# A change to a kernel

A Trainium2 kernel in Tile. Each change is traced through the code before it is run; then its result is given, and at the end why.

## The inputs

From the reference program:

~~~python
D_MODEL = 1024
BATCH = 1
SEQ = 512
DEPTH = 2
MIX_WIDTH = D_MODEL // 2
N_BRANCH = 3
NORM_EPS = 1e-6
SGU_GROUPS = 4
SGU_CHUNK = 128
SGU_WIDTH = MIX_WIDTH
SGU_GROUP_DIM = SGU_WIDTH // SGU_GROUPS
SWA_HEADS = 8
SWA_KV_HEADS = 2
SWA_HEAD_DIM = MIX_WIDTH // SWA_HEADS
SWA_GROUP = SWA_HEADS // SWA_KV_HEADS
WINDOW = 128
ROPE_THETA = 500000.0
ROPE_DIM = SWA_HEAD_DIM // 4
DN_HEADS = 4
DN_HEAD_DIM = MIX_WIDTH // DN_HEADS
DN_CONV = 4
DN_CHUNK = 64
D_FF = ((8 * D_MODEL // 3 + 255) // 256) * 256
IN_WIDTHS = (SGU_WIDTH, SGU_WIDTH,
             SWA_HEADS * SWA_HEAD_DIM, SWA_KV_HEADS * SWA_HEAD_DIM, SWA_KV_HEADS * SWA_HEAD_DIM,
             3 * MIX_WIDTH, MIX_WIDTH, DN_HEADS, DN_HEADS,
             N_BRANCH * D_MODEL)
IN_COLS = sum(IN_WIDTHS)
kernel_name = 'hybrid_gated_parallel_mixers'
_first_inputs = setup_inputs
~~~

The reference program's inputs, by name, type and shape:

~~~text
x: float32 [1, 512, 1024]
positions: int32 [1, 512]
attn_norm: float32 [2, 1024]
w_in: float32 [2, 1024, 6920]
sgu_ln_g: float32 [2, 512]
sgu_ln_b: float32 [2, 512]
sgu_w: float32 [2, 4, 128, 128]
sgu_b: float32 [2, 4, 128]
attn_sinks: float32 [2, 8]
dn_conv_w: float32 [2, 4, 1536]
dn_a_log: float32 [2, 4]
dn_dt_bias: float32 [2, 4]
dn_norm: float32 [2, 128]
w_branch: float32 [2, 3, 512, 1024]
w_out: float32 [2, 1024, 1024]
ffn_norm: float32 [2, 1024]
w_gate_up: float32 [2, 1024, 5632]
w_down: float32 [2, 2816, 1024]
final_norm: float32 [1024]
~~~

## The kernel

This version passes the check below. Parts that the changes do not touch are left out, as marked.

~~~python
import math
from contextlib import ExitStack, nullcontext
import numpy as np
import concourse.bass as bass
import concourse.tile as tile
from concourse import mybir
from concourse._compat import with_exitstack
F32 = mybir.dt.float32
F32R = mybir.dt.float32r
I32 = mybir.dt.int32
AF = mybir.ActivationFunctionType
ALU = mybir.AluOpType
PE = mybir.EngineType.PE
AX = mybir.AxisListType
P = 128
T = 512
NCH = T // P
D = 1024
KT = D // P
DEPTH = 2
FF = 2816
KF = FF // P
EPS = 1e-6
HEAD_PERM = [0, 4, 1, 5, 2, 6, 3, 7]
LEVELS = [16, 32]
CI_QKV, CI_U, CI_Q, CI_V, CI_Z, CI_G = 0, 12, 16, 20, 24, 28
N_CI = 52
PAGES = {"kv": 2, "aq": 4, "fm": 12, "zg": 4, "gv": 4, "ax": 8, "la": 8, "kd": 4, "gt": 4}
BANKS = {"pa": 2, "pd": 2}
N_ROT = 5
PRIO = 6000
def f32_bits(v, bits):
    m, e = math.frexp(v)
    return math.ldexp(round(m * (1 << bits)), e - bits)
class Issue:
    def __init__(self):
        self.now = 0.0
        self.events = {}
        self.streams = []
    def spawn(self, rank, gen, delay=0.0):
        self.streams.append([rank, len(self.streams), gen, self.now + delay, None])
        self.streams.sort(key=lambda s: s[:2])
    def set(self, name, delay=0.0):
        self.events[name] = self.now + delay
    def run(self):
# ... lines 46 to 71 left out
def hybrid_kernel(ctx, tc, x0, pos, wi, wkv, wb, wo, wg, wd, gn, convw, lngb, sguw, sgub,
                  sinks, alog, dtb, dnn, out, depth=DEPTH, dbg=None):
    nc = tc.nc
    PSUM = bass.MemoryType.PSUM
    dbg = dbg or {}
    const = ctx.enter_context(tc.tile_pool(name="const", bufs=1))
    lay = ctx.enter_context(tc.tile_pool(name="lay", bufs=1))
    base = ctx.enter_context(tc.tile_pool(name="base", bufs=1))
    wst = ctx.enter_context(tc.tile_pool(name="wst", bufs=3))
    psum = ctx.enter_context(tc.tile_pool(name="psum", bufs=4, space=PSUM))
    dram = ctx.enter_context(tc.tile_pool(name="dram", bufs=1, space=bass.MemoryType.DRAM))
    uid = [0]
    def nm(s):
        uid[0] += 1
        return f"{s}_{uid[0]}"
    pools = {}
    def pg(tag, name, shape=(P, T), dt=F32):
        return pools["mix"].tile(list(shape), dt, tag=tag, name=nm(name), bufs=PAGES[tag])
    def rot(name):
        return base.tile([P, T], F32, tag="rot", name=nm(name), bufs=N_ROT)
    def mm_bank():
        return psum.tile([P, 512], F32, tag="mm", name=nm("mm"))
    def bank(tag):
        return psum.tile([P, 512], F32, tag=tag, name=nm(tag), bufs=BANKS[tag])
    def cst(shape, name, dt=F32):
        return const.tile(shape, dt, name=name, tag=name)
    def wload(src, n=1024, ahead=True):
        st = wst.tile([P, 1024], F32, tag="st", name=nm("st"), bufs=2)
        hi = wst.tile([P, 1024], F32R, tag="wh", name=nm("wh"))
        lo = wst.tile([P, 1024], F32R, tag="wl", name=nm("wl"))
        with tc.high_priority() if ahead else nullcontext():
            nc.sync.dma_start(st[:, :n], src)
            nc.scalar.copy(hi[:, :n], st[:, :n])
            nc.vector.tensor_tensor(lo[:, :n], st[:, :n], hi[:, :n].bitcast(F32), ALU.subtract)
        return hi, lo
    xp = tc.tile_pool(name="x0", bufs=1, reuse_waits="tile")
# ... lines 108 to 111 left out
    for k in range(KT):
        if k % 2 == 0 and k < 6:
            kv0.append(wload(wkv[0, k // 2], 528, False))
        xt = x0p.tile([P, T], F32, name=f"x0_{k}")
# ... lines 116 to 118 left out
    ones = cst([P, P], "ones")
    nc.gpsimd.memset(ones, 1.0)
    def tri(name, pattern, base_, cm, cmp):
        t = cst([P, P], name)
        nc.gpsimd.affine_select(t, ones, pattern=pattern, compare_op=cmp, fill=0.0, base=base_,
                                channel_multiplier=cm)
        return t
    ident = tri("ident", [[1, P]], 0, -1, ALU.is_equal)
    tri_le = tri("tri_le", [[1, P]], 0, -1, ALU.is_ge)
    tri_gt = tri("tri_gt", [[-1, P]], 0, 1, ALU.is_gt)
    blk = {}
    tmp = tc.tile_pool(name="tmpc", bufs=1, reuse_waits="tile")
    tmpc = tmp.__enter__()
    for b in (16, 32, 64):
        t = cst([P, P], f"blk{b}") if b == 16 else tmpc.tile([P, P], F32, name=f"blk{b}")
# ... lines 134 to 146 left out
    amask = cst([P, 2, P], "amask")
    zer = tmpc.tile([P, P], F32, name="zer")
# ... lines 149 to 160 left out
    def rope_tables():
        with tc.tile_pool(name="rope", bufs=1) as rp:
            pi32 = rp.tile([P, NCH], I32, name="pi32")
            nc.sync.dma_start(pi32, pos)
            pf = rp.tile([P, NCH], F32, name="pf")
            nc.vector.tensor_copy(pf, pi32)
            inv = rp.tile([P, NCH, 8], F32, name="inv")
            for j in range(8):
                nc.vector.memset(inv[:, :, j:j + 1], float(np.float32(500000.0) ** np.float32(-(2 * j) / 16.0)))
            ang = rp.tile([P, NCH, 8], F32, name="ang")
            nc.vector.tensor_tensor(ang, inv, pf.unsqueeze(2).broadcast_to([P, NCH, 8]), ALU.mult)
            magic = 12582912.0
            n = rp.tile([P, NCH, 8], F32, name="n")
            nh = rp.tile([P, NCH, 8], F32, name="nh")
# ... lines 175 to 188 left out
            w = rp.tile([P, NCH, 8], F32, name="w")
# ... lines 190 to 194 left out
    MM = 0.215
    def fm_acc(ps, w, off, xs, first, last):
        wh, wl = w
        for i, (xh, xl) in enumerate(xs):
            sl = slice(off + i * P, off + (i + 1) * P)
            nc.tensor.matmul(ps, lhsT=wh[:, sl], rhs=xh, start=first and i == 0, stop=False)
            nc.tensor.matmul(ps, lhsT=wh[:, sl], rhs=xl, start=False, stop=False)
            nc.tensor.matmul(ps, lhsT=wl[:, sl], rhs=xh, start=False, stop=last and i == len(xs) - 1)
            yield 3 * MM, 0.0
    def fm_tile(src, xs):
        ps = mm_bank()
        yield from fm_acc(ps, wload(src), 0, xs, True, True)
        return ps
# ... lines 208 to 222 left out
    def split_hl(k):
        return (base.tile([P, T], F32R, tag=f"hH{k}", name=nm("hH")),
                base.tile([P, T], F32R, tag=f"hL{k}", name=nm("hL")))
    class Norm:
        def __init__(self, gi, final=False, split=KT - 1):
            self.gi = gi
            self.final = final
            self.split = split
            self.accs = []
            self.xs = []
# ... lines 233 to 248 left out
            if self.final:
                nc.gpsimd.tensor_scalar(xt, xt, g, 1.0, ALU.mult, ALU.mult)
        def finish(self):
            ps = bank("pa")
            for c in range(NCH):
                nc.tensor.matmul(ps[:, c:c + 1], lhsT=self.accs[0][:, c * P:(c + 1) * P], rhs=ones[:, 0:1],
                                 start=True, stop=True)
            ms = base.tile([P, NCH], F32, tag="ms", name=nm("ms"), bufs=2)
            nc.vector.tensor_scalar(ms, ps[:, :NCH], 1.0 / D, EPS, ALU.mult, ALU.add)
            self.rst = base.tile([P, NCH], F32, tag="rst", name=nm("rst"), bufs=2)
            nc.gpsimd.tensor_tensor(self.rst, ms, nhalf[:, :NCH], ALU.pow)
            dg = rot("dg")
            nc.vector.tensor_tensor(dg.rearrange("p (c t) -> p c t", c=NCH),
                                    ident.unsqueeze(1).broadcast_to([P, NCH, P]),
                                    self.rst.unsqueeze(2).broadcast_to([P, NCH, P]), ALU.mult)
            yield 4 * MM, 3.0
            pr = bank("pa")
            nc.tensor.matmul(pr, lhsT=ones, rhs=dg, start=True, stop=True)
            self.rep = base.tile([P, T], F32, tag="rep", name=nm("rep"))
            nc.scalar.copy(self.rep, pr)
            issue.set(f"rep{self.gi}")
            yield 4 * MM, 0.0
    xscr = dram.tile([KT, P, T], F32, name="xscr")
    def dump(name, ap):
        if name in dbg:
            nc.sync.dma_start(dbg[name], ap)
    def layer(l, norm, first=None):
        issue.spawn(0, norm.finish(), 0.0 if first else 4.0)
        xs = norm.xs
        mix = tc.tile_pool(name=f"mix{l}", bufs=1, reuse_waits="tile")
        pools["mix"] = mix.__enter__()
        def lp(shape, name, src, pool=lay):
            t = pool.tile(shape, F32, tag=name, name=nm(name))
            nc.sync.dma_start(t, src)
            return t
# ... lines 284 to 289 left out
        nsnk = lay.tile([P, 8], F32, tag="nsnk", name=nm("nsnk"))
        nc.vector.tensor_scalar(nsnk, snk, -1.0, None, ALU.mult)
        def br_tiles(th, tl):
            return ([pg(th, "brH", dt=F32R) for i in range(4)], [pg(tl, "brL", dt=F32R) for i in range(4)])
        kraw = pg("kv", "kraw", [P, NCH, P])
        ba = lay.tile([P, NCH, 8], F32, tag="ba", name=nm("ba"))
# ... lines 296 to 299 left out
        rst8 = lay.tile([P, NCH], F32, tag="rst8", name=nm("rst8"))
        nc.vector.tensor_scalar(rst8, rst, 0.125, None, ALU.mult)
        rsth = lay.tile([P, NCH], F32, tag="rsth", name=nm("rsth"))
# ... lines 303 to 308 left out
        def small(name, n=16, bufs=1):
            return lay.tile([P, n], F32, tag=name, name=nm(name), bufs=bufs)
        def v44(t):
            return t.rearrange("p (c h) -> p c h", h=4)
        bet = small("bet")
# ... lines 314 to 334 left out
        nc.vector.scalar_tensor_tensor(spl, spl, 2.0, sx, ALU.mult, ALU.add)
        ea = small("ea", 4)
        nc.scalar.activation(ea, al, AF.Exp)
        nc.vector.tensor_scalar(ea, ea, -1.0, None, ALU.mult)
        gg = small("gg")
        nc.vector.tensor_tensor(v44(gg), v44(spl), ea.unsqueeze(1).broadcast_to([P, NCH, 4]), ALU.mult)
        pgs = bank("pa")
        for i, lt in enumerate((tri_le, tri_gt, ones)):
            nc.tensor.matmul(pgs[:, 16 * i:16 * i + 16], lhsT=lt, rhs=gg, start=True, stop=True)
        ex = small("ex", 48)
        nc.scalar.activation(ex, pgs[:, :48], AF.Exp)
        egc, ekd, ecd = ex[:, 0:16], ex[:, 16:32], ex[:, 32:48]
        negc = small("negc")
        nc.vector.tensor_scalar(negc, egc, -1.0, None, ALU.mult)
        dump("gg", gg)
        dump("ex", ex)
        dump("bet", bet)
        def dn_conv(which, h, name):
            ti = which * 4 + h
            dst = pg("fm", name)
            ps = yield from fm_tile(wi[l, CI_QKV + ti], xs)
            pre = rot("pre")
            nc.vector.tensor_tensor(pre, ps, rep, ALU.mult)
            cv = rot("cv")
            nc.scalar.activation(cv, pre, AF.Copy, scale=cw[:, ti, 3:4])
            for i in (2, 1, 0):
                n = 3 - i
                nc.vector.scalar_tensor_tensor(cv[:, n:], pre[:, :T - n], cw[:, ti, i:i + 1], cv[:, n:],
                                               ALU.mult, ALU.add)
            nc.scalar.activation(pre, cv, AF.Tanh, scale=0.5)
            nc.vector.scalar_tensor_tensor(dst, pre, 1.0, cv, ALU.add, ALU.mult)
            return dst
        def h2(t):
            return t.rearrange("p (h i) -> p h i", h=2)
        def bc(m):
            return m.unsqueeze(1).broadcast_to([P, 2, P])
        halves = []
        def hb():
            if halves:
                return halves.pop()
            t = bank("pd")
            halves.append(t[:, 256:512])
            return t[:, 0:256]
        def hs(hl):
            return slice(hl * P, (hl + 1) * P)
        blkscr = dram.tile([16, 16 * 1032], F32, name=nm("blkscr"), tag="blkscr")
        class Delta:
            def __init__(self, gi, wk):
                self.gi, self.wk = gi, wk
                self.kd = [pg("kd", "kd") for _ in range(2)]
                self.k, self.q, self.v = [], [], []
                self.la, self.ssq, self.sj, self.nk = [], {}, {}, {}
                self.S = [None]
                self.U = {}
            def wt(self, shape, name, bufs=1):
                return self.wk.tile(shape, F32, tag=name, name=nm(name), bufs=bufs)
            def col(self, c):
                return 4 * c + 2 * self.gi
            def decay(self):
                for c in range(NCH):
                    col = self.col(c)
                    lg = self.wt([P, 2, P], "Tm", 2)
                    for hl in range(2):
                        nc.gpsimd.tensor_scalar(lg[:, hl, :], tri_gt, gg[:, col + hl:col + hl + 1], 1.0,
                                                ALU.mult, ALU.mult)
                    yield 0.0, 1.2
                    la = pg("la", "la", [P, 2, 2, P])
                    ps = hb()
                    for hl in range(2):
                        nc.tensor.matmul(ps[:, hs(hl)], lhsT=lg[:, hl, :], rhs=tri_le, start=True, stop=True)
                    nc.scalar.activation(la[:, :, 1, :], h2(ps), AF.Exp)
                    nc.gpsimd.tensor_tensor(la[:, :, 1, :], la[:, :, 1, :], bc(tri_le), ALU.mult)
                    self.la.append(la)
                    yield 2 * MM, 1.0
            def keys(self):
                wt = self.wt
                for hl in range(2):
                    yield f"k{l}{2 * self.gi + hl}"
                for c in range(NCH):
                    tk = slice(c * P, (c + 1) * P)
                    col = self.col(c)
                    la = self.la[c]
                    pt, pgm = hb(), hb()
                    for hl in range(2):
                        nc.tensor.transpose(pt[:, hs(hl)], self.k[hl][:, tk], ident)
                    for hl in range(2):
                        nc.tensor.matmul(pgm[:, hs(hl)], lhsT=self.k[hl][:, tk], rhs=self.k[hl][:, tk],
                                         start=True, stop=True)
                    ss = wt([P, 2], "ss", 2)
                    jk = wt([P, P], "ojk", 1)
                    for hl in range(2):
                        nc.scalar.activation(jk, pt[:, hs(hl)], AF.Square, accum_out=ss[:, hl:hl + 1])
                    nc.vector.tensor_scalar(ss, ss, 4 * EPS, None, ALU.add)
                    nk = wt([P, 2], "nk", 8)
                    nc.gpsimd.tensor_tensor(nk, ss, half[:, :2], ALU.pow)
                    sj = wt([P, 2], "sj", 8)
                    nc.vector.reciprocal(sj, ss)
                    nc.vector.tensor_tensor(sj, sj, bet[:, col:col + 2], ALU.mult)
                    kds = wt([P, 2], "kds", 2)
                    nc.vector.tensor_tensor(kds, sj, ekd[:, col:col + 2], ALU.mult)
                    self.sj[c], self.nk[c] = sj, nk
                    for hl in range(2):
                        nc.vector.scalar_tensor_tensor(la[:, hl, 0, :], pgm[:, hs(hl)], sj[:, hl:hl + 1],
                                                       la[:, hl, 1, :], ALU.mult, ALU.mult)
                    m = 8 * self.gi + 2 * c
                    nc.gpsimd.dma_start(blkscr[m:m + 2, :P * P].rearrange("h (j i) -> j h i", i=P), la[:, :, 0, :])
                    for hl in range(2):
                        nc.vector.tensor_scalar(self.kd[hl][:, tk], pt[:, hs(hl)], kds[:, hl:hl + 1], None, ALU.mult)
                    yield 3 * MM, 1.2
            def queries(self):
# ... lines 445 to 447 left out
                for c in range(NCH):
                    tk = slice(c * P, (c + 1) * P)
                    la = self.la[c]
                    pq, pgm = hb(), hb()
                    for hl in range(2):
                        nc.tensor.transpose(pq[:, hs(hl)], self.q[hl][:, tk], ident)
                    for hl in range(2):
                        nc.tensor.matmul(pgm[:, hs(hl)], lhsT=self.k[hl][:, tk], rhs=self.q[hl][:, tk],
                                         start=True, stop=True)
                    ss = wt([P, 2], "ssq", 8)
                    jk = wt([P, P], "ojk", 1)
# ... lines 459 to 466 left out
            def values(self):
                for hl in range(2):
                    yield f"v{l}{2 * self.gi + hl}"
                for c in range(NCH):
                    tk = slice(c * P, (c + 1) * P)
                    pt = hb()
                    for hl in range(2):
                        nc.tensor.transpose(pt[:, hs(hl)], self.v[hl][:, tk], ident)
                    for hl in range(2):
                        nc.scalar.activation(self.v[hl][:, tk], pt[:, hs(hl)], AF.Copy,
                                             scale=self.nk[c][:, hl:hl + 1])
                    yield MM, 1.0
            def solve(self, c):
# ... lines 480 to 488 left out
                for b in LEVELS:
                    py = hb()
                    for hl in range(2):
                        nc.tensor.matmul(py[:, hs(hl)], lhsT=la[:, hl, 0, :], rhs=Tm[:, hl, :], start=True, stop=True)
                    ys = wt([P, 2, P], "ys", 2)
                    nc.vector.tensor_tensor(ys, h2(py), bc(lmt[b]), ALU.mult)
                    yield 2 * MM, 0.9
                    pz = hb()
                    if b == 16:
                        for hl in range(2):
                            nc.tensor.matmul(pz[:, hs(hl)], lhsT=U[:, hl, :], rhs=ys[:, hl, :], start=True, stop=True)
                        nc.vector.tensor_tensor(Tm, Tm, h2(pz), ALU.subtract)
                        U = wt([P, 2, P], "U", 6)
                        for hl in range(2):
                            nc.vector.transpose(U[:, hl, :], Tm[:, hl, :])
                    else:
                        pw = hb()
                        for hl in range(2):
                            nc.tensor.matmul(pw[0:64, hl * 64:(hl + 1) * 64], lhsT=U[0:64, hl, 0:64],
                                             rhs=ys[0:64, hl, 0:64], start=True, stop=True)
                            nc.tensor.matmul(pz[:, hs(hl)], lhsT=ys[:, hl, :], rhs=U[:, hl, :], start=True, stop=True)
                        nc.vector.tensor_tensor(Tm[0:64, :, 0:64], Tm[0:64, :, 0:64],
                                                pw[0:64, 0:128].rearrange("p (h i) -> p h i", h=2), ALU.subtract)
# ... lines 512 to 529 left out
            def solves(self):
                for c in range(NCH):
                    if c >= 3:
                        yield f"o{l}{self.gi}{c - 3}"
                    yield f"blocks{l}"
                    yield from self.solve(c)
            def scan(self):
                for hl in range(2):
                    yield f"z{l}"
                for c in range(NCH):
# ... lines 540 to 559 left out
                    if c < NCH - 1:
# ... lines 561 to 567 left out
                        else:
                            for hl in range(2):
                                nc.vector.scalar_tensor_tensor(Sn[:, hl, :], S[:, hl, :],
                                                               ecd[:, col + hl:col + hl + 1],
                                                               pS[:, hs(hl)], ALU.mult, ALU.add)
                        self.S.append(Sn)
                    o_ = U
                    if c > 0:
                        pq = hb()
                        for hl in range(2):
                            nc.tensor.matmul(pq[:, hs(hl)], lhsT=self.q[hl][:, tk], rhs=S[:, hl, :],
                                             start=True, stop=True)
                        nc.vector.tensor_tensor(o_, h2(pq), egc[:, col:col + 2].unsqueeze(2).broadcast_to([P, 2, P]),
                                                ALU.mult)
                    pa = hb()
                    for hl in range(2):
                        nc.tensor.matmul(pa[:, hs(hl)], lhsT=la[:, hl, 1, :], rhs=y[:, hl, :], start=True, stop=True)
                    if c > 0:
                        nc.vector.tensor_tensor(o_, h2(pa), o_, ALU.add)
                    else:
                        nc.scalar.copy(o_, h2(pa))
                    ms = wt([P, 2], "oms", 2)
                    jk = wt([P, P], "ojk", 1)
# ... lines 591 to 601 left out
        def blocks(wk):
            def wt(shape, name):
                return wk.tile(shape, F32, tag=name, name=nm(name))
            nx = wt([P, 16, 16], "nx")
            nc.gpsimd.dma_start(nx, blkscr.rearrange("m (n r) -> m n r", r=2064)[:, :, 0:2048]
                                .rearrange("m n (j x) -> (m n) j x", x=P)[:, :, 0:16])
            nc.vector.tensor_scalar(nx, nx, -1.0, None, ALU.mult)
            tb = wt([P, 16, 16], "tb")
            nc.gpsimd.memset(tb, 0.0)
            nc.gpsimd.memset(tb.rearrange("p a b -> p (a b)")[:, 0:256:17], 1.0)
            prd = wt([P, 240], "prd")
            for i in range(1, 16):
                v = prd[:, :i * i].rearrange("p (c k) -> p c k", k=i)
                nc.vector.tensor_tensor(v, tb[:, 0:i, 0:i].rearrange("p k c -> p c k"),
                                        nx[:, 0:i, i].unsqueeze(1).broadcast_to([P, i, i]), ALU.mult)
                nc.vector.tensor_reduce(tb[:, i, 0:i], v, axis=AX.X, op=ALU.add)
            ub = nx
            nc.vector.tensor_copy(ub, tb.rearrange("p i c -> p c i"))
            cc = wt([P, 2, 16, 16], "cols")
            for i, t in enumerate((tb, ub)):
                sc_ = dram.tile([P, 256], F32, name=nm("sc"), tag=f"sc{i}")
                nc.gpsimd.dma_start(sc_, t.rearrange("p a b -> p (a b)"))
                nc.gpsimd.dma_start(cc[:, i], sc_.rearrange("(m n) (i c) -> (n i) m c", n=8, c=16))
            return cc
        def gelu2(x):
            w = rot("gw")
            nc.scalar.activation(w, x, AF.Square)
            nc.vector.scalar_tensor_tensor(w, w, 1.0 / 0.044715, x, ALU.add, ALU.mult)
            nc.scalar.activation(w, w, AF.Tanh, scale=0.044715 * math.sqrt(2.0 / math.pi))
            nc.vector.scalar_tensor_tensor(x, w, 1.0, x, ALU.add, ALU.mult)
        def sgu_params():
            wsT = pg("kd", "wsT", [P, 4, P])
            nc.sync.dma_start(wsT, sguw[l])
            nc.gpsimd.tensor_tensor(wsT, wsT, tri_le.unsqueeze(1).broadcast_to([P, 4, P]), ALU.mult)
            off = pg("kd", "off", [P, 4, P])
            nc.sync.dma_start(off, sgub[l])
            ps = bank("pa")
            nc.tensor.matmul(ps, lhsT=ones, rhs=wsT.rearrange("p g t -> p (g t)"), start=True, stop=True)
            for g in range(4):
                nc.vector.scalar_tensor_tensor(off[:, g, :], ps[:, hs(g)], lnc[:, 4 + g:5 + g], off[:, g, :],
                                               ALU.mult, ALU.add)
            return wsT, off
        def v_proj():
            banks = yield from tm_group([wi[l, CI_V + j] for j in range(4)], 512, xs)
            for c in range(NCH):
                gv = pg("gv", "gv", [P, T])
                nc.scalar.activation(gv, banks[c], AF.Copy, scale=rst[:, c:c + 1])
                gelu2(gv)
                vns.append(gv)
                issue.set(f"gv{l}{c}", 4.0 + 2.5 * c)
        def u_proj():
            for m in range(4):
                ps = yield from fm_tile(wi[l, CI_U + m], xs)
                u = pg("gt", "u", [P, T])
                nc.vector.tensor_tensor(u, ps, rep, ALU.mult)
                gelu2(u)
                us.append(u)
            issue.set(f"u{l}", 5.0)
        def sgu():
# ... lines 661 to 664 left out
            for c in range(NCH):
                yield f"gv{l}{c}"
                gv = vns[c]
                st6 = lay.tile([P, 6], F32, tag="st6", name=nm("st6"), bufs=2)
                nc.vector.bn_stats(st6, gv)
                mv = lay.tile([P, 2], F32, tag="mv", name=nm("mv"), bufs=2)
                nc.vector.bn_aggr(mv, st6)
                rs = lay.tile([P, 1], F32, tag="rs", name=nm("rs"), bufs=2)
                nc.vector.tensor_scalar(rs, mv[:, 1:2], 4 * EPS, None, ALU.add)
                nc.gpsimd.tensor_tensor(rs, rs, nhalf[:, 0:1], ALU.pow)
                nc.vector.tensor_scalar(gv, gv, mv[:, 0:1], rs, ALU.subtract, ALU.mult)
                yield 0.0, 3.5
                pm = bank("pa")
                for g in range(4):
                    nc.tensor.matmul(pm[:, hs(g)], lhsT=gv[:, hs(g)], rhs=wsT[:, g, :], start=True, stop=True)
                for g in range(4):
                    nc.vector.scalar_tensor_tensor(gv[:, hs(g)], pm[:, hs(g)], lnc[:, g:g + 1], off[:, g, :],
                                                   ALU.mult, ALU.add)
                yield 4 * MM, 1.0
# ... lines 684 to 693 left out
        def q_proj():
            banks = yield from tm_group([wi[l, CI_Q + j] for j in range(4)], 512, xs)
            for c in range(NCH):
                qk = pg("aq", "aq", [P, 8, 64])
                nc.scalar.activation(qk.rearrange("p h d -> p (h d)"), banks[c], AF.Copy,
                                     scale=rst8[:, c:c + 1])
                qks.append(qk)
            issue.set(f"aq{l}", 3.0)
        def rope(t, co, si, n, name):
            x4 = t[:, :, 0:16].rearrange("p h (a d) -> p h a d", a=2)
            ra = lay.tile([P, 8, 2, 8], F32, tag="ra", name=nm("ra"))[:, :n]
            rb = lay.tile([P, 8, 2, 8], F32, tag="rb", name=nm("rb"))[:, :n]
            nc.gpsimd.tensor_tensor(ra, x4, co.unsqueeze(2).broadcast_to([P, n, 2, 8]), ALU.mult)
            nc.gpsimd.tensor_tensor(rb, x4, si.unsqueeze(2).broadcast_to([P, n, 2, 8]), ALU.mult)
            nc.gpsimd.tensor_tensor(x4[:, :, 0, :], ra[:, :, 0, :], rb[:, :, 1, :], ALU.subtract)
            nc.gpsimd.tensor_tensor(x4[:, :, 1, :], ra[:, :, 1, :], rb[:, :, 0, :], ALU.add)
        def attn_prep():
# ... lines 711 to 713 left out
            for hk in range(2):
                rope(kraw.rearrange("p c (h d) -> p c h d", h=2)[:, :, hk, :], cosT, sinT, NCH, "k")
            yield 0.0, 3.0
            pk = bank("pa")
            for c in range(NCH):
                nc.tensor.transpose(pk[:, hs(c)], kraw[:, c, :], ident)
            kT = pg("ax", "kT", [P, NCH, P])
            nc.scalar.copy(kT, pk.rearrange("p (c t) -> p c t", c=NCH))
            qT.append(kT)
            yield 2 * MM, 0.0
            yield f"aq{l}"
            for c in range(NCH):
# ... lines 726 to 729 left out
                if c >= 2:
                    yield f"at{l}0{c - 2}"
                    yield f"at{l}1{c - 2}"
                pq = bank("pa")
                for j in range(4):
                    nc.tensor.transpose(pq[:, hs(j)], qk[:, 2 * j:2 * j + 2, :].rearrange("p h d -> p (h d)"), ident)
                t = pg("ax", "qT", [P, 4, P])
                nc.scalar.copy(t, pq.rearrange("p (j t) -> p j t", j=4))
                qT.append(t)
                issue.set(f"qT{l}{c}", 1.0)
                yield 2 * MM, 0.0
        def attn_pair(qk, qT, kT, c, j):
            def small2(name, n=2):
                return lay.tile([P, n], F32, tag=name, name=nm(name), bufs=4)
            c0 = max(c - 1, 0)
            nb = c - c0 + 1
            w = nb * P
            sk = nsnk[:, 2 * j:2 * j + 2]
            pl = bank("pa")
            mxv = small2("mxv")
            pr = pg("ax", "pr", [P, 2, 256])
            for a in range(2):
                rows = slice(a * 64, (a + 1) * 64)
                o = pl[:, a * 256:a * 256 + w]
                nc.tensor.matmul(o.rearrange("p (b t) -> p b t", t=P), lhsT=qT[rows, j, :],
                                 rhs=kT[rows, c0:c + 1, :], start=True, stop=True)
                nc.vector.tensor_tensor_reduce(pr[:, a, :w], o, amask[:, 2 - nb:, :].rearrange("p b t -> p (b t)"),
                                               1.0, -3e38, ALU.add, ALU.max, accum_out=mxv[:, a:a + 1])
            ng = small2("ng")
            nc.vector.scalar_tensor_tensor(ng, mxv, -1.0, sk, ALU.mult, ALU.min)
            es, rsum = small2("es"), small2("rsum")
            nc.vector.tensor_tensor(es, ng, sk, ALU.subtract)
            for a in range(2):
                nc.scalar.activation(pr[:, a, :w], pr[:, a, :w], AF.Exp, bias=ng[:, a:a + 1],
                                     accum_out=rsum[:, a:a + 1])
            nc.scalar.activation(es, es, AF.Exp)
            yield nb * 2 * MM, 2.4
            pp = bank("pa")
            for a in range(2):
                for bb in range(nb):
                    nc.tensor.transpose(pp[:, hs(a * nb + bb)], pr[:, a, bb * P:(bb + 1) * P], ident)
            pT = pg("ax", "pT", [P, 4, P])
            nc.scalar.copy(pT[:, :2 * nb, :], pp[:, :2 * w].rearrange("p (i t) -> p i t", t=P))
            nc.vector.tensor_tensor(rsum, rsum, es, ALU.add)
            nc.vector.reciprocal(rsum, rsum)
            yield nb * MM, 1.0
            po = bank("pa")
            for a in range(2):
                for bb in range(nb):
                    nc.tensor.matmul(po[:, a * 64:(a + 1) * 64], lhsT=pT[:, a * nb + bb, :],
                                     rhs=vt[:, c0 + bb, a * 64:(a + 1) * 64], start=bb == 0, stop=bb == nb - 1)
            nc.vector.tensor_tensor(qk[:, 2 * j:2 * j + 2, :], po[:, :P].rearrange("p (h d) -> p h d", h=2),
                                    rsum.unsqueeze(2).broadcast_to([P, 2, 64]), ALU.mult)
            yield nb * 2 * MM, 0.2
        def attention(s):
            for c in range(NCH):
                yield f"qT{l}{c}"
                for j in (s, s + 2):
                    yield from attn_pair(qks[c], qT[c + 1], qT[0], c, j)
                issue.set(f"at{l}{s}{c}")
        def to_branch(key, srcs, tags, events):
            for e in events:
                yield e
            bH, bL = br[key] = br_tiles(*tags)
            for i, s in enumerate(srcs):
                pt = bank("pa")
                for c in range(NCH):
                    nc.tensor.transpose(pt[:, hs(c)], s(i, c), ident)
                nc.scalar.copy(bH[i], pt)
                nc.vector.tensor_tensor(bL[i], pt, bH[i].bitcast(F32), ALU.subtract)
                yield 2 * MM, 1.0
            issue.set(f"{key}{l}", 1.0)
        merged = [None] * KT
        gts = {}
        def gate(bi, m, tag):
            pgt = yield from fm_tile(wi[l, CI_G + bi * KT + m], xs)
            gt = pg(tag, "gt")
            with tc.high_priority():
                nc.vector.tensor_tensor(gt, pgt, rep, ALU.mult)
                nc.scalar.activation(gt, gt, AF.Tanh, scale=0.5)
            gts[bi, m] = gt
        def branch(bi, key, first):
            w = None
            for m in range(KT):
# ... lines 814 to 828 left out
        def z_proj():
            banks = yield from tm_group([wi[l, CI_Z + j] for j in range(4)], 512, xs)
            for c in range(NCH):
                z = zg[c]
                nc.scalar.activation(z, banks[c], AF.Tanh, scale=rsth[:, c:c + 1])
                nc.vector.scalar_tensor_tensor(z, z, 1.0, banks[c], ALU.add, ALU.mult)
                zv = z.rearrange("p (h e) -> p h e", h=4)
                nc.vector.scalar_tensor_tensor(zv, zv, rsth[:, c:c + 1], dn.unsqueeze(1).broadcast_to([P, 4, P]),
                                               ALU.mult, ALU.mult)
            issue.set(f"z{l}")
        def keys_done():
            for e in d:
                yield f"kk{l}{e.gi}"
            cols.append(blocks(dw))
            issue.set(f"blocks{l}", 24.0)
        def dn_stream(e):
            yield from e.decay()
            yield from e.keys()
            issue.set(f"kk{l}{e.gi}")
        def qv_stream(e):
            yield f"kk{l}{e.gi}"
            yield from e.queries()
            yield from e.values()
            yield from e.scan()
        zg = [pg("zg", "zg", [P, T]) for c in range(NCH)]
        qks, qT, vns, us, br, cols = [], [], [], [], {}, []
        dwp = tc.tile_pool(name=f"dw{l}", bufs=1, reuse_waits="tile")
        dw = dwp.__enter__()
        d = [Delta(gi, dw) for gi in range(2)]
        for e in d:
            issue.spawn(2, dn_stream(e), 6.0)
            issue.spawn(3, e.solves())
            issue.spawn(1, qv_stream(e))
        issue.spawn(4, keys_done())
        issue.spawn(5, attn_prep())
        for i in range(2):
            issue.spawn(6, attention(i))
# ... lines 866 to 919 left out
        with tc.tile_pool(name=f"ffn{l}", bufs=1, reuse_waits="tile") as fp:
# ... lines 921 to 923 left out
            for i in range(KF):
# ... lines 925 to 934 left out
                ah = fp.tile([P, T], F32R, tag=f"aH{i}", name=nm("aH"))
                al_ = fp.tile([P, T], F32R, tag=f"aL{i}", name=nm("aL"))
# ... lines 937 to 941 left out
            for m in range(KT):
# ... lines 943 to 946 left out
                if last:
                    xt = fp.tile([P, T], F32, tag=f"xf{m}", name=nm("xf"))
# ... lines 949 to 963 left out
    norm = Norm(0, split=4)
# ... lines 965 to 967 left out
    issue = Issue()
    def layers(norm):
        for l in range(depth):
            norm = yield from layer(l, norm, kv0 if l == 0 else None)
# ... lines 972 to 974 left out
def _tiles_fm(w):
    K, C = w.shape
    return w.reshape(K // P, P, C // P, P).transpose(2, 1, 0, 3).reshape(C // P, P, K)
def _tiles_tm(w):
    K, C = w.shape
    return w.reshape(K // (2 * P), 2, P, C).transpose(0, 2, 1, 3).reshape(K // (2 * P), P, 2 * C)
def _rep(a):
    return np.ascontiguousarray(np.broadcast_to(a[..., None, :], a.shape[:-1] + (P,) + a.shape[-1:]))
def _layout(x, positions, attn_norm, w_in, sgu_ln_g, sgu_ln_b, sgu_w, sgu_b, attn_sinks, dn_conv_w, dn_a_log,
            dn_dt_bias, dn_norm, w_branch, w_out, ffn_norm, w_gate_up, w_down, final_norm):
    L = w_in.shape[0]
# ... lines 986 to 992 left out
        wkv.append(_tiles_tm(np.concatenate([k, vb, be, a], axis=1)))
# ... lines 994 to 1017 left out
_ORDER = ["x0", "pos", "wi", "wkv", "wb", "wo", "wg", "wd", "gn", "convw", "lngb", "sguw", "sgub", "sinks",
          "alog", "dtb", "dnn"]
def kernel(**inputs):
# ... lines 1021 to 1025 left out
    for name in _ORDER:
        a = np.ascontiguousarray(lay[name])
        arrays[f"in_{name}"] = a
        args.append(nc.dram_tensor(f"in_{name}", a.shape, mybir.dt.from_np(a.dtype), kind="ExternalInput").ap())
    out = nc.dram_tensor("out", (KT, P, T), F32, kind="ExternalOutput").ap()
# ... lines 1031 to 1036 left out
~~~

## The check

Each version is built for the chip and then run in the instruction-level simulator with its race detector on. The run must end, and the outputs must be finite and agree with the reference within bounds. A version can fail by a data race, a semaphore race, a deadlock, NaN or inf, wrong values, a read of memory that it has not written, or a refusal by the build. The simulator fills memory that was never written with NaN and refuses most reads of bytes that still belong to an earlier tile. Tile gives a tile its slot at its first write; tiles of one tag take their slots in the order in which the code first writes them, while other ready work may be reordered; a deadlock over slots is found when the kernel is built.

## Change 1, to the kernel above

~~~diff
--- before.py
+++ after.py
@@ -26,9 +26,10 @@
 CI_QKV, CI_U, CI_Q, CI_V, CI_Z, CI_G = 0, 12, 16, 20, 24, 28
 N_CI = 52
 PAGES = {"kv": 2, "aq": 4, "fm": 12, "zg": 4, "gv": 4, "ax": 8, "la": 8, "kd": 4, "gt": 4}
-BANKS = {"pa": 2, "pd": 2}
+BANKS = {"px": 4}
 N_ROT = 5
-PRIO = 6000
+GG = 8.0
+BLOCKS = 32.0
 def f32_bits(v, bits):
     m, e = math.frexp(v)
     return math.ldexp(round(m * (1 << bits)), e - bits)
@@ -249,7 +250,7 @@
             if self.final:
                 nc.gpsimd.tensor_scalar(xt, xt, g, 1.0, ALU.mult, ALU.mult)
         def finish(self):
-            ps = bank("pa")
+            ps = bank("px")
             for c in range(NCH):
                 nc.tensor.matmul(ps[:, c:c + 1], lhsT=self.accs[0][:, c * P:(c + 1) * P], rhs=ones[:, 0:1],
                                  start=True, stop=True)
@@ -262,7 +263,7 @@
                                     ident.unsqueeze(1).broadcast_to([P, NCH, P]),
                                     self.rst.unsqueeze(2).broadcast_to([P, NCH, P]), ALU.mult)
             yield 4 * MM, 3.0
-            pr = bank("pa")
+            pr = bank("px")
             nc.tensor.matmul(pr, lhsT=ones, rhs=dg, start=True, stop=True)
             self.rep = base.tile([P, T], F32, tag="rep", name=nm("rep"))
             nc.scalar.copy(self.rep, pr)
@@ -273,7 +274,7 @@
         if name in dbg:
             nc.sync.dma_start(dbg[name], ap)
     def layer(l, norm, first=None):
-        issue.spawn(0, norm.finish(), 0.0 if first else 4.0)
+        issue.spawn(0, norm.finish(), 12.0 if first else 4.0)
         xs = norm.xs
         mix = tc.tile_pool(name=f"mix{l}", bufs=1, reuse_waits="tile")
         pools["mix"] = mix.__enter__()
@@ -338,17 +339,19 @@
         nc.vector.tensor_scalar(ea, ea, -1.0, None, ALU.mult)
         gg = small("gg")
         nc.vector.tensor_tensor(v44(gg), v44(spl), ea.unsqueeze(1).broadcast_to([P, NCH, 4]), ALU.mult)
-        pgs = bank("pa")
-        for i, lt in enumerate((tri_le, tri_gt, ones)):
-            nc.tensor.matmul(pgs[:, 16 * i:16 * i + 16], lhsT=lt, rhs=gg, start=True, stop=True)
-        ex = small("ex", 48)
-        nc.scalar.activation(ex, pgs[:, :48], AF.Exp)
+        ex, negc = small("ex", 48), small("negc")
         egc, ekd, ecd = ex[:, 0:16], ex[:, 16:32], ex[:, 32:48]
-        negc = small("negc")
-        nc.vector.tensor_scalar(negc, egc, -1.0, None, ALU.mult)
-        dump("gg", gg)
-        dump("ex", ex)
-        dump("bet", bet)
+        def decays():
+            pgs = bank("px")
+            for i, lt in enumerate((tri_le, tri_gt, ones)):
+                nc.tensor.matmul(pgs[:, 16 * i:16 * i + 16], lhsT=lt, rhs=gg, start=True, stop=True)
+            nc.scalar.activation(ex, pgs[:, :48], AF.Exp)
+            nc.vector.tensor_scalar(negc, egc, -1.0, None, ALU.mult)
+            dump("gg", gg)
+            dump("ex", ex)
+            dump("bet", bet)
+            yield 3 * MM, 0.0
+        issue.spawn(1, decays(), GG)
         def dn_conv(which, h, name):
             ti = which * 4 + h
             dst = pg("fm", name)
@@ -368,13 +371,11 @@
             return t.rearrange("p (h i) -> p h i", h=2)
         def bc(m):
             return m.unsqueeze(1).broadcast_to([P, 2, P])
-        halves = []
         def hb():
-            if halves:
-                return halves.pop()
-            t = bank("pd")
-            halves.append(t[:, 256:512])
-            return t[:, 0:256]
+            return bank("px")[:, :256]
+        def hb2():
+            t = bank("px")
+            return t[:, :256], t[:, 256:]
         def hs(hl):
             return slice(hl * P, (hl + 1) * P)
         blkscr = dram.tile([16, 16 * 1032], F32, name=nm("blkscr"), tag="blkscr")
@@ -414,7 +415,7 @@
                     tk = slice(c * P, (c + 1) * P)
                     col = self.col(c)
                     la = self.la[c]
-                    pt, pgm = hb(), hb()
+                    pt, pgm = hb2()
                     for hl in range(2):
                         nc.tensor.transpose(pt[:, hs(hl)], self.k[hl][:, tk], ident)
                     for hl in range(2):
@@ -448,7 +449,7 @@
                 for c in range(NCH):
                     tk = slice(c * P, (c + 1) * P)
                     la = self.la[c]
-                    pq, pgm = hb(), hb()
+                    pq, pgm = hb2()
                     for hl in range(2):
                         nc.tensor.transpose(pq[:, hs(hl)], self.q[hl][:, tk], ident)
                     for hl in range(2):
@@ -493,7 +494,7 @@
                     ys = wt([P, 2, P], "ys", 2)
                     nc.vector.tensor_tensor(ys, h2(py), bc(lmt[b]), ALU.mult)
                     yield 2 * MM, 0.9
-                    pz = hb()
+                    pz, pw = hb2()
                     if b == 16:
                         for hl in range(2):
                             nc.tensor.matmul(pz[:, hs(hl)], lhsT=U[:, hl, :], rhs=ys[:, hl, :], start=True, stop=True)
@@ -502,7 +503,6 @@
                         for hl in range(2):
                             nc.vector.transpose(U[:, hl, :], Tm[:, hl, :])
                     else:
-                        pw = hb()
                         for hl in range(2):
                             nc.tensor.matmul(pw[0:64, hl * 64:(hl + 1) * 64], lhsT=U[0:64, hl, 0:64],
                                              rhs=ys[0:64, hl, 0:64], start=True, stop=True)
@@ -572,17 +572,15 @@
                                                                pS[:, hs(hl)], ALU.mult, ALU.add)
                         self.S.append(Sn)
                     o_ = U
-                    if c > 0:
-                        pq = hb()
-                        for hl in range(2):
+                    pq, pa = hb2()
+                    for hl in range(2):
+                        nc.tensor.matmul(pa[:, hs(hl)], lhsT=la[:, hl, 1, :], rhs=y[:, hl, :], start=True, stop=True)
+                        if c > 0:
                             nc.tensor.matmul(pq[:, hs(hl)], lhsT=self.q[hl][:, tk], rhs=S[:, hl, :],
                                              start=True, stop=True)
+                    if c > 0:
                         nc.vector.tensor_tensor(o_, h2(pq), egc[:, col:col + 2].unsqueeze(2).broadcast_to([P, 2, P]),
                                                 ALU.mult)
-                    pa = hb()
-                    for hl in range(2):
-                        nc.tensor.matmul(pa[:, hs(hl)], lhsT=la[:, hl, 1, :], rhs=y[:, hl, :], start=True, stop=True)
-                    if c > 0:
                         nc.vector.tensor_tensor(o_, h2(pa), o_, ALU.add)
                     else:
                         nc.scalar.copy(o_, h2(pa))
@@ -635,7 +633,7 @@
             nc.gpsimd.tensor_tensor(wsT, wsT, tri_le.unsqueeze(1).broadcast_to([P, 4, P]), ALU.mult)
             off = pg("kd", "off", [P, 4, P])
             nc.sync.dma_start(off, sgub[l])
-            ps = bank("pa")
+            ps = bank("px")
             nc.tensor.matmul(ps, lhsT=ones, rhs=wsT.rearrange("p g t -> p (g t)"), start=True, stop=True)
             for g in range(4):
                 nc.vector.scalar_tensor_tensor(off[:, g, :], ps[:, hs(g)], lnc[:, 4 + g:5 + g], off[:, g, :],
@@ -674,7 +672,7 @@
                 nc.gpsimd.tensor_tensor(rs, rs, nhalf[:, 0:1], ALU.pow)
                 nc.vector.tensor_scalar(gv, gv, mv[:, 0:1], rs, ALU.subtract, ALU.mult)
                 yield 0.0, 3.5
-                pm = bank("pa")
+                pm = bank("px")
                 for g in range(4):
                     nc.tensor.matmul(pm[:, hs(g)], lhsT=gv[:, hs(g)], rhs=wsT[:, g, :], start=True, stop=True)
                 for g in range(4):
@@ -714,7 +712,7 @@
             for hk in range(2):
                 rope(kraw.rearrange("p c (h d) -> p c h d", h=2)[:, :, hk, :], cosT, sinT, NCH, "k")
             yield 0.0, 3.0
-            pk = bank("pa")
+            pk = bank("px")
             for c in range(NCH):
                 nc.tensor.transpose(pk[:, hs(c)], kraw[:, c, :], ident)
             kT = pg("ax", "kT", [P, NCH, P])
@@ -730,7 +728,7 @@
                 if c >= 2:
                     yield f"at{l}0{c - 2}"
                     yield f"at{l}1{c - 2}"
-                pq = bank("pa")
+                pq = bank("px")
                 for j in range(4):
                     nc.tensor.transpose(pq[:, hs(j)], qk[:, 2 * j:2 * j + 2, :].rearrange("p h d -> p (h d)"), ident)
                 t = pg("ax", "qT", [P, 4, P])
@@ -738,61 +736,63 @@
                 qT.append(t)
                 issue.set(f"qT{l}{c}", 1.0)
                 yield 2 * MM, 0.0
-        def attn_pair(qk, qT, kT, c, j):
+        def attn_pair(qk, qT, kT, c, a, jj):
             def small2(name, n=2):
                 return lay.tile([P, n], F32, tag=name, name=nm(name), bufs=4)
             c0 = max(c - 1, 0)
             nb = c - c0 + 1
             w = nb * P
-            sk = nsnk[:, 2 * j:2 * j + 2]
-            pl = bank("pa")
+            heads = slice(4 * jj + a, 4 * jj + a + 3, 2)
+            rows = slice(a * 64, (a + 1) * 64)
+            sk = nsnk[:, heads]
+            pl = bank("px")
             mxv = small2("mxv")
             pr = pg("ax", "pr", [P, 2, 256])
-            for a in range(2):
-                rows = slice(a * 64, (a + 1) * 64)
-                o = pl[:, a * 256:a * 256 + w]
-                nc.tensor.matmul(o.rearrange("p (b t) -> p b t", t=P), lhsT=qT[rows, j, :],
-                                 rhs=kT[rows, c0:c + 1, :], start=True, stop=True)
-                nc.vector.tensor_tensor_reduce(pr[:, a, :w], o, amask[:, 2 - nb:, :].rearrange("p b t -> p (b t)"),
-                                               1.0, -3e38, ALU.add, ALU.max, accum_out=mxv[:, a:a + 1])
+            for i in range(2):
+                nc.tensor.matmul(pl[:, i * 256:i * 256 + w].rearrange("p (b t) -> p b t", t=P),
+                                 lhsT=qT[rows, 2 * jj + i, :], rhs=kT[rows, c0:c + 1, :], start=True, stop=True)
+            for i in range(2):
+                nc.vector.tensor_tensor_reduce(pr[:, i, :w], pl[:, i * 256:i * 256 + w],
+                                               amask[:, 2 - nb:, :].rearrange("p b t -> p (b t)"),
+                                               1.0, -3e38, ALU.add, ALU.max, accum_out=mxv[:, i:i + 1])
             ng = small2("ng")
             nc.vector.scalar_tensor_tensor(ng, mxv, -1.0, sk, ALU.mult, ALU.min)
             es, rsum = small2("es"), small2("rsum")
             nc.vector.tensor_tensor(es, ng, sk, ALU.subtract)
-            for a in range(2):
-                nc.scalar.activation(pr[:, a, :w], pr[:, a, :w], AF.Exp, bias=ng[:, a:a + 1],
-                                     accum_out=rsum[:, a:a + 1])
+            for i in range(2):
+                nc.scalar.activation(pr[:, i, :w], pr[:, i, :w], AF.Exp, bias=ng[:, i:i + 1],
+                                     accum_out=rsum[:, i:i + 1])
             nc.scalar.activation(es, es, AF.Exp)
-            yield nb * 2 * MM, 2.4
-            pp = bank("pa")
-            for a in range(2):
+            yield nb * 2 * MM, 2.6
+            pp = bank("px")
+            for i in range(2):
                 for bb in range(nb):
-                    nc.tensor.transpose(pp[:, hs(a * nb + bb)], pr[:, a, bb * P:(bb + 1) * P], ident)
+                    nc.tensor.transpose(pp[:, hs(i * nb + bb)], pr[:, i, bb * P:(bb + 1) * P], ident)
             pT = pg("ax", "pT", [P, 4, P])
             nc.scalar.copy(pT[:, :2 * nb, :], pp[:, :2 * w].rearrange("p (i t) -> p i t", t=P))
             nc.vector.tensor_tensor(rsum, rsum, es, ALU.add)
             nc.vector.reciprocal(rsum, rsum)
             yield nb * MM, 1.0
-            po = bank("pa")
-            for a in range(2):
+            po = bank("px")
+            for i in range(2):
                 for bb in range(nb):
-                    nc.tensor.matmul(po[:, a * 64:(a + 1) * 64], lhsT=pT[:, a * nb + bb, :],
+                    nc.tensor.matmul(po[:, i * 64:(i + 1) * 64], lhsT=pT[:, i * nb + bb, :],
                                      rhs=vt[:, c0 + bb, a * 64:(a + 1) * 64], start=bb == 0, stop=bb == nb - 1)
-            nc.vector.tensor_tensor(qk[:, 2 * j:2 * j + 2, :], po[:, :P].rearrange("p (h d) -> p h d", h=2),
+            nc.vector.tensor_tensor(qk[:, heads, :], po[:, :P].rearrange("p (h d) -> p h d", h=2),
                                     rsum.unsqueeze(2).broadcast_to([P, 2, 64]), ALU.mult)
             yield nb * 2 * MM, 0.2
         def attention(s):
             for c in range(NCH):
                 yield f"qT{l}{c}"
-                for j in (s, s + 2):
-                    yield from attn_pair(qks[c], qT[c + 1], qT[0], c, j)
+                for jj in range(2):
+                    yield from attn_pair(qks[c], qT[c + 1], qT[0], c, s, jj)
                 issue.set(f"at{l}{s}{c}")
         def to_branch(key, srcs, tags, events):
             for e in events:
                 yield e
             bH, bL = br[key] = br_tiles(*tags)
             for i, s in enumerate(srcs):
-                pt = bank("pa")
+                pt = bank("px")
                 for c in range(NCH):
                     nc.tensor.transpose(pt[:, hs(c)], s(i, c), ident)
                 nc.scalar.copy(bH[i], pt)
@@ -840,7 +840,7 @@
             for e in d:
                 yield f"kk{l}{e.gi}"
             cols.append(blocks(dw))
-            issue.set(f"blocks{l}", 24.0)
+            issue.set(f"blocks{l}", BLOCKS)
         def dn_stream(e):
             yield from e.decay()
             yield from e.keys()
@@ -856,7 +856,7 @@
         dw = dwp.__enter__()
         d = [Delta(gi, dw) for gi in range(2)]
         for e in d:
-            issue.spawn(2, dn_stream(e), 6.0)
+            issue.spawn(2, dn_stream(e), GG)
             issue.spawn(3, e.solves())
             issue.spawn(1, qv_stream(e))
         issue.spawn(4, keys_done())
~~~

### Trace

1. Hunks in order.
 - Constants: `BANKS` becomes `{"px": 4}`; `PRIO` goes; `GG = 8.0` and `BLOCKS = 32.0` arrive.
 - `finish`: `ps` and `pr` move to tag px, and its first-layer delay goes from 0.0 to 12.0.
 - Decay factors: the `pgs` matmuls, the Exp into `ex` and the write of `negc` move into a stream `decays()`, rank 1, delay `GG`.
 - `halves` goes; `hb()` gives 256 columns of its own bank; `hb2()` gives both halves of one bank.
 - `keys`, `queries`, `solve`, `scan`: pairs come from `hb2()`; in `scan` the `pa` matmuls precede the `pq` evacuation.
 - `sgu_params`, `sgu`, `attn_prep`, `to_branch`: pa becomes px.
 - `attn_pair`: a pair is now two heads of one row half `a`, with `heads = slice(4 * jj + a, 4 * jj + a + 3, 2)`; `attention(s)` passes `s` as `a`.
 - `keys_done` and `dn_stream` delays change.

2. PSUM space. The pool default is `bufs=4`, used by tag "mm". Before: mm 4 + pa 2 + pd 2 = 8 banks. After: mm 4 + px 4 = 8. Each tile is 512 fp32 = 2 KiB. The Trainium skill's PSUM page gives 8 banks of 2 KiB, so the total is exactly full as before.

3. Are any old names left? In the printed code every `bank("pa")` and `bank("pd")` is replaced, `halves` has no other use, and `tc.high_priority()` takes no `PRIO`. The left-out lines of `solve`, `scan`, `branch` and `tm_group` cannot be checked for these names; nothing printed points at one.

4. Who writes `ex` before its first read? `ex, negc = small("ex", 48), small("negc")` only names tiles; the slices `egc, ekd, ecd` are views. The writer is `nc.scalar.activation(ex, pgs[:, :48], AF.Exp)` inside `decays`, due at now + 8.0. The first printed reader outside `decays` is `ekd[:, col:col + 2]` in `keys`. `keys` runs after `yield from e.decay()`, a stream of rank 2 spawned with `GG` no earlier than `decays`. `decay()` itself does not read `ex`: it reads `gg`, `tri_gt` and `tri_le`, which are written in place before the spawn. It yields twice per chunk, so eight yields pass for c = 0..3, and then `keys` waits for both `k{l}..` events. `decays` is due no later, has the better rank, and waits on no event. The body of `run` is left out, but its sort key is `s[:2]`, rank first. For `decays` to come after `keys` it would have to be skipped through all those steps.

5. Other readers of `ex` and `negc`: `scan` uses `egc` and `ecd`, and `qv_stream` opens with `yield f"kk{l}{e.gi}"`, set after `keys`. `queries` stands behind the same event. For layer 1, `ex` has one slot in `lay`; its write waits for layer 0's readers, all written earlier in the code. The dumps sit behind their writers. Closed.

6. The delay of 12.0 on `finish`. Does the layer read `norm.rst` too soon? The wait lies in the left-out lines near 296 to 299. `finish` is a stream that cannot have run when `layer` has just spawned it, even with delay 0.0, and later layers already delay it 4.0; `issue.set(f"rep{self.gi}")` is the event available for the wait. A deferral of time then only moves the issue. The kv projection may hold "mm" banks meanwhile, whereas `finish` takes px, so no slot cycle forms between them.

7. Deadlock over px. Could a tile need a slot whose holder is released only by later code? `finish`: `ps` is read by the `tensor_scalar` before the yield, `pr` by `scalar.copy`. `decays`: read by Exp and done. `keys`: `pt` is last read by the `kd` writes before the yield. `values`, `sgu`, `to_branch`, `attn_prep`: likewise. `attn_pair`: `pl`, `pp` and `po` are each evacuated before their own yield. `py` is read before its yield. So each printed holder finishes in its own segment, and live px tiles are at most two at a time (such as `pq` plus a neighbour). Four slots in code order cannot cycle there. The left-out middle of `scan` may hold an `hb()` longer; no printed line shows that.

8. Accumulation bits. `hb2` places two outputs in one bank. The skill's PSUM page says a first matmul clears bits, not data, over the bank and its written quadrants. In `keys`: two transposes and two single matmuls with `start=True, stop=True`; no open group is disturbed. In `solve`, `pw[0:64, ...]` (columns 256 to 383) and `pz` (0 to 255) are single matmuls as well. In `scan`, the loop does pa hl=0, pq hl=0, pa hl=1, pq hl=1, all single. In `po`, i=0 completes bb=0,1 before i=1 starts. No partial sum is cut.

9. Bank collisions. In `keys` ScalarE reads `pt` while VectorE reads `pgm` in the same bank; in `scan` two VectorE reads follow four matmuls. These are ordinary accesses to one tile, whose same-bank pairs across engines are serialized. The PSUM page warns about different row tiles writing one bank: in `attn_pair` both matmuls now use the same `rows`, so one bank `pl` sees one row tile; the other stream's `a` has its own bank, handed over only after reads. Within `solve`, K=64 at rows 0..63 (`pw`) and K=128 (`pz`) share a bank. Is that a row-tile conflict? Both start at row 0 and overlap in the array rows, so they are not disjoint row tiles running side by side, and the old `hb(), hb()` could likewise share a bank.

10. `scan` reorder. `pa` reads `la` and `y`; the write target is `o_ = U`. Formerly `o_` was written before `pa` for c > 0, so `y` had to be distinct from `U` for right values. Moving the read earlier cannot give a stale operand. For c = 0, `pq` is never written and never read: the `else` copies only `pa`. For c = 3, `S` is still read, `pq` is written for both hl, then multiplied, then `pa` is added. Each VectorE instruction has one PSUM tensor.

11. Head indices. `qT` chunk j holds slots 2j (rows 0..63) and 2j+1 (rows 64..127). New pairs: j = 2jj + i, slot 4jj + 2i + a. a=0,jj=0: slice(0,3,2) = 0,2. a=1,jj=0: 1,3. a=0,jj=1: slice(4,7,2) = 4,6. a=1,jj=1: slice(5,8,2) = 5,7. All eight slots once. Keys use `kT[rows]` and values `vt[..., a*64:(a+1)*64]`, the same kv head a. `HEAD_PERM = [0, 4, 1, 5, ...]` puts kv head in the parity, so both agree. `nsnk[:, heads]` is [P, 2] with step 2, matching `mxv`.

12. Shapes at c=0: nb=1, w=128; `pr[:, 0, :128]` and `pr[:, 1, :128]` written; transposes go to `pp` blocks 0,1; `pT[:, :2]` copied. At c=3: c0=2, w=256, blocks 0..3, `pT[:, :4]`. Everything read is written. `qk[:, heads, :]` is [P,2,64], as is `po[:, :P]` viewed.

13. Does writing `qk` disturb queries? `qT[c+1]` was copied whole before event `qT{l}{c}`. The streams write disjoint heads; ax use per pair (one `pr`, one `pT`) is unchanged: kT 1 + two qT + 4 = 7 of 8, with later qT gated by both `at` events.

14. `blocks` timing: 32.0 only delays `issue.set`; the slots of tags U and Tm are guarded by events `o..` and `blocks{l}`, not by time, in the printed lines.

15. Weighing: no fault follows from the printed lines. The riskiest new access is `ekd` in `keys` on a deferred `ex`; it is closed by `issue.spawn(1, decays(), GG)` ahead of `issue.spawn(2, dn_stream(e), GG)`. The residue is hidden lines in `scan` and `solve` and slot cycles from the new order. The forecast is a pass.

Verdict before the run: it passes the check (chance of passing: 86 in 100).

### Result

The version passed the check.

## Why change 1 passed

A near version failed with a data race:

~~~text
PsumBankConflict: PSUM bank conflict (core 0): PE WRITE(px_485_2256) and the earlier PE WRITE(px_485_2256) both use PSUM bank 4, partitions 0-31, and nothing orders them: the earlier instruction is PE instruction #894 and engine PE is only synchronized with PE instructions through #887. PSUM collision: two Tensor Engine matmuls from different row tiles (stationary operands at SBUF partitions 0 and 64, tiling mode 64x128) write the same PSUM bank quadrant (partitions 0-127 and 0-127) without ordering. The PE array runs different row tiles of one tiling mode concurrently; on trn2 this is NRT error 1004 (PSUM_COLLISION) at 4 or more fp32 columns per matmul and silently wrong sums at 1-2 columns [cut]
~~~

From that version to this one (the hunks that bear on the fault; one other is left out):

~~~diff
--- before.py
+++ after.py
@@ -737,5 +737,5 @@
                 issue.set(f"qT{l}{c}", 1.0)
                 yield 2 * MM, 0.0
-        def attn_pair(qk, qT, kT, c, j):
+        def attn_pair(qk, qT, kT, c, a, jj):
             def small2(name, n=2):
                 return lay.tile([P, n], F32, tag=name, name=nm(name), bufs=4)
@@ -743,29 +743,30 @@
             nb = c - c0 + 1
             w = nb * P
-            sk = nsnk[:, 2 * j:2 * j + 2]
+            heads = slice(4 * jj + a, 4 * jj + a + 3, 2)
+            rows = slice(a * 64, (a + 1) * 64)
+            sk = nsnk[:, heads]
             pl = bank("px")
             mxv = small2("mxv")
             pr = pg("ax", "pr", [P, 2, 256])
-            for a in range(2):
-                rows = slice(a * 64, (a + 1) * 64)
-                nc.tensor.matmul(pl[:, a * 256:a * 256 + w].rearrange("p (b t) -> p b t", t=P), lhsT=qT[rows, j, :],
-                                 rhs=kT[rows, c0:c + 1, :], start=True, stop=True)
-            for a in range(2):
-                nc.vector.tensor_tensor_reduce(pr[:, a, :w], pl[:, a * 256:a * 256 + w],
+            for i in range(2):
+                nc.tensor.matmul(pl[:, i * 256:i * 256 + w].rearrange("p (b t) -> p b t", t=P),
+                                 lhsT=qT[rows, 2 * jj + i, :], rhs=kT[rows, c0:c + 1, :], start=True, stop=True)
+            for i in range(2):
+                nc.vector.tensor_tensor_reduce(pr[:, i, :w], pl[:, i * 256:i * 256 + w],
                                                amask[:, 2 - nb:, :].rearrange("p b t -> p (b t)"),
-                                               1.0, -3e38, ALU.add, ALU.max, accum_out=mxv[:, a:a + 1])
+                                               1.0, -3e38, ALU.add, ALU.max, accum_out=mxv[:, i:i + 1])
             ng = small2("ng")
             nc.vector.scalar_tensor_tensor(ng, mxv, -1.0, sk, ALU.mult, ALU.min)
             es, rsum = small2("es"), small2("rsum")
             nc.vector.tensor_tensor(es, ng, sk, ALU.subtract)
-            for a in range(2):
-                nc.scalar.activation(pr[:, a, :w], pr[:, a, :w], AF.Exp, bias=ng[:, a:a + 1],
-                                     accum_out=rsum[:, a:a + 1])
+            for i in range(2):
+                nc.scalar.activation(pr[:, i, :w], pr[:, i, :w], AF.Exp, bias=ng[:, i:i + 1],
+                                     accum_out=rsum[:, i:i + 1])
             nc.scalar.activation(es, es, AF.Exp)
-            yield nb * 2 * MM, 2.4
+            yield nb * 2 * MM, 2.6
             pp = bank("px")
-            for a in range(2):
+            for i in range(2):
                 for bb in range(nb):
-                    nc.tensor.transpose(pp[:, hs(a * nb + bb)], pr[:, a, bb * P:(bb + 1) * P], ident)
+                    nc.tensor.transpose(pp[:, hs(i * nb + bb)], pr[:, i, bb * P:(bb + 1) * P], ident)
             pT = pg("ax", "pT", [P, 4, P])
             nc.scalar.copy(pT[:, :2 * nb, :], pp[:, :2 * w].rearrange("p (i t) -> p i t", t=P))
@@ -784,6 +785,6 @@
             for c in range(NCH):
                 yield f"qT{l}{c}"
-                for j in (s, s + 2):
-                    yield from attn_pair(qks[c], qT[c + 1], qT[0], c, j)
+                for jj in range(2):
+                    yield from attn_pair(qks[c], qT[c + 1], qT[0], c, s, jj)
                 issue.set(f"at{l}{s}{c}")
         def to_branch(key, srcs, tags, events):
~~~

The riskiest place was the pair of score matmuls into `pl`. This change issues both before either `tensor_tensor_reduce`, so no VectorE read stands between them. What keeps it right is `rows = slice(a * 64, (a + 1) * 64)` outside `for i in range(2)`: both matmuls take the same 64 partitions, one row tile.

The near version issued the two matmuls back to back with `rows` computed from the loop's own `a`, partitions 0 and then 64. The message names just that: stationary operands at partitions 0 and 64, tiling mode 64x128, one px bank, PE #894 with PE synchronized only through #887.

The original kernel also used both row halves in one `pl`. There the reduce of half 0 stood between the matmuls, and the other engine's access to the same bank serialized them.

The rule is in the message and in the Trainium skill's PSUM page: different row tiles must not write one PSUM bank at the same time, and software must order them. The new `heads` slices keep the results in their right slots: 0,2 and 1,3, then 4,6 and 5,7.

The trace in hindsight. The forecast was right. Step 9 decided it, with "both matmuls now use the same `rows`"; step 11's head indices recount correctly.

Step 7's "at most two at a time" is a guess: part of `scan` is left out. Step 15 ranks `ekd` as the riskiest access, while the near run shows `pl` broke.

Steps 3, 4, 6, 7 and 14 lean partly on left-out lines of `run`, `scan`, `solve` or the layer. The pass settles, for the build and simulator, the px slot doubt and the order of `ex` before `keys`. It settles nothing about the chip, which was not run.

To carry over. When matmuls that share a PSUM bank are moved next to each other, compare the start partitions of their stationary operands. If these are different row tiles, find the access that still orders the two writes, for example another engine's read between them.
